# A change to a kernel

A Trainium2 kernel in raw Bass. Each change is traced through the code before it is run; then its result is given, and at the end why.

## The inputs

From the reference program:

~~~python
D_MODEL = 1024
BATCH = 1
SEQ = 512
DEPTH = 1
GRID_W = 64
CTX_LEN = 256
N_Q_HEADS = 8
N_KV_HEADS = 2
HEAD_DIM = 64
GROUP = N_Q_HEADS // N_KV_HEADS
ATTN_DIM = N_Q_HEADS * HEAD_DIM
KV_DIM = N_KV_HEADS * HEAD_DIM
CONV_DIM = D_MODEL - ATTN_DIM
MIX_DIM = ATTN_DIM + CONV_DIM
CONV_K = 3
OFF_K = ATTN_DIM
OFF_V = OFF_K + KV_DIM
OFF_B = OFF_V + KV_DIM
OFF_C = OFF_B + CONV_DIM
OFF_U = OFF_C + CONV_DIM
MIX_IN_DIM = OFF_U + CONV_DIM
D_FF = 2816
N_MOD = 9
ROPE_THETA = 10000.0
Q_BLOCK = 128
ATTN_SCALE = HEAD_DIM ** -0.5
EPS = 1e-6
D_MIX = D_MODEL
RET_HEADS = 4
RET_WIDTH = D_MIX // 2
RET_DK = RET_WIDTH // RET_HEADS
RET_DV = RET_WIDTH // RET_HEADS
GLA_HEADS = 4
GLA_WIDTH = D_MIX - RET_WIDTH
GLA_DV = GLA_WIDTH // GLA_HEADS
GLA_DK = GLA_DV // 2
GLA_RANK = 16
GLA_GATE_NORM = 16.0
CHUNK = 64
ROPE_BASE = 10000.0
N_KEYS = 128
N_EXPERTS = N_KEYS * N_KEYS
PEER_HEADS = 8
PEER_TOPK = 16
PEER_DQ = 256
PEER_BLOCK = 128
N_MOD_2 = 6
IN_COLS = sum(IN_SIZES)
def setup_inputs(seed=0):
    out = dict(first_inputs(seed))
    for name, value in second_inputs(seed + 1).items():
        if name != "x":
            out[name + "_2"] = value
    return out
def setup_inputs(seed=0):
    import zlib
    import numpy as np
    out = dict(_drawn_inputs(seed))
    spreads = {}
    factors = {'norm_ffn1': 4.836,
     'q_norm': 8.0,
     'k_norm': 8.0,
     'attn_out_norm': 3.888,
     'conv_out_norm': 3.896,
     'norm_ffn2': 5.283,
     'norm1_w_2': 5.11,
     'norm2_w_2': 4.561,
     'gla_gk_bias_f_2': 7.121,
     'gla_gk_bias_b_2': 7.716,
     'norm_f_w_2': 2.837}
    for name, (base, spread) in spreads.items():
        noise = np.random.default_rng([zlib.crc32(name.encode()), seed]).standard_normal(out[name].shape)
        drawn = base * np.exp(spread * noise) if base else spread * noise
        out[name] = __import__('jax').numpy.asarray(drawn.astype(out[name].dtype))
    for name, factor in factors.items():
        out[name] = (out[name] * factor).astype(out[name].dtype)
    return out
~~~

## The kernel

This version passes the check below. Parts that the changes do not touch are left out, as marked.

~~~python
from contextlib import ExitStack
import concourse.bass as bass
import numpy as np
from concourse import mybir
F32 = mybir.dt.float32
F32R = mybir.dt.float32r
U32 = mybir.dt.uint32
I32 = mybir.dt.int32
ALU = mybir.AluOpType
ACT = mybir.ActivationFunctionType
AX_X = mybir.AxisListType.X
ds = bass.ds
P = 128
D = 1024
# ... lines 15 to 17 left out
TC = T + C
# ... lines 19 to 23 left out
TILE = KD * P
SLOT = 4096
# ... lines 26 to 28 left out
MOD_COLS = 4 * P
# ... lines 30 to 37 left out
GLA_SCALE = 64 ** -0.5
CHUNK = 64
NCH = T // CHUNK
# ... lines 41 to 47 stand in the diff
for _name, _n in (("tokens", 6), ("ffn1_in", 44), ("ffn1_out", 16), ("q", 4), ("k", 1), ("v", 1), ("gb", 4), ("vT", 1),
                  ("gc", 4), ("u", 4), ("rope_q", 4), ("rope_k", 1), ("kdup", 2), ("scores", 32),
                  ("mix_out", 8), ("ffn2_in", 22), ("ffn2_out", 8), ("tokens2", 2), ("rq", 4), ("rk", 4),
                  ("rv", 8), ("rg", 4), ("gq", 2), ("gk", 2), ("gv", 8), ("gg", 4), ("lr", 1),
                  ("rope_r", 8), ("decay", 4), ("ret", 24), ("gla0", 9), ("gla1", 9), ("w_out", 8),
                  ("peer_q", 16), ("keys", 2), ("peer_s", 8), ("xb", 4), ("xtok", 4), ("rows", 2)):
    UNIT[_name] = _at
# ... lines 55 to 72 left out
ROWS = {}
# ... lines 74 to 82 left out
CONST = {}
# ... lines 84 to 89 left out
N_CONST = _at
# ... lines 91 to 97 left out
def constants():
    t = np.zeros((P, N_CONST), np.float32)
    def put(name, value):
        at, n = CONST[name]
# ... lines 102 to 140 left out
def build(nc, a, out):
    with ExitStack() as ctx:
        def sb(name, cols, dt=F32, parts=P):
            return ctx.enter_context(nc.sbuf_tensor(name, [parts, cols], dt))
        def sb_split(name, cols):
            at = -(-nc.sbuf_base // 32) * 32
# ... lines 147 to 149 left out
        def sem(name):
            return ctx.enter_context(nc.semaphore(name))
        acc = pb("acc", [P, 4, 512])
# ... lines 153 to 155 left out
        cst = sb("cst", N_CONST)
        resid = sb("resid", KD * TC)
        hid, hid_parts = sb_split("hid", 2 * KD * TC)
        wring, wring_parts = sb_split("wring", 2 * SLOT)
        modw = sb("modw", 2 * TILE)
        arena, arena_parts = sb_split("arena", 17148)
# ... lines 162 to 166 left out
        squares = sb("squares", 2 * TC)
        rstd = sb("rstd", TC)
        tmp = sb("tmp", TC)
# ... lines 170 to 174 left out
        modrows = sb("modrows", MOD_COLS)
        def c_(name, parts=P):
            at, n = CONST[name]
            return cst[0:parts, at:at + n]
        def v_(name, j=0, n=1):
            at = ROWS[name][0] + j
            return vec[:, at:at + n]
        ident, ones = c_("ident"), c_("ones")
# ... lines 183 to 205 left out
        def hi(at, *shape):
            n = int(np.prod(shape))
            v = hid[:, at:at + n]
            if len(shape) == 2:
                return v.rearrange("p (a b) -> p a b", a=shape[0])
            if len(shape) == 3:
                return v.rearrange("p (a b c) -> p a b c", a=shape[0], b=shape[1])
            return v
# ... lines 214 to 224 left out
        cos_pairs, sin_pairs = hi(0, T), hi(T, T)
# ... lines 226 to 228 left out
        gq = modw[:, 0:2 * T].rearrange("p (a t) -> p a t", a=2)
        lr = modw[0:32, 2 * T:2 * T + TC]
        dist, cos_halves, sin_halves = hi(0, N_DIST), hi(1152, T), hi(1664, T)
        DX, DC = hi(3072, 2, N_DX), hi(4864, 2, N_DC)
        la = hi(6144, 2 * 2, TC).rearrange("p (d a) t -> p d a t", d=2)
        retP = hi(9216, 2, T)
        gG, gE, gkt, gS = ar(6144, 2, TC), ar(7680, 2, TC), ar(9216, 2, T), ar(10240, 2, NCH, P)
        gla_decay = dec[:, 48:64].rearrange("p (a c) -> p a c", a=2)
# ... lines 237 to 260 stand in the diff
        tok_loaded, tok2_loaded = sem("tok_loaded"), sem("tok2_loaded")
        const_loaded, vec_loaded = sem("const_loaded"), sem("vec_loaded")
        dist_loaded, keys_loaded = sem("dist_loaded"), sem("keys_loaded")
        w_loaded = [sem(f"w_loaded{i}") for i in range(W_RING)]
        w_high, w_ready = sem("w_high"), sem("w_ready")
        f_loaded = [sem(f"f_loaded{i}") for i in range(2)]
# ... lines 267 to 273 stand in the diff
        rows_zeroed, vec_turned, vec_ready, cond_ready = sem("rows_zeroed"), sem("vec_turned"), sem("vec_ready"), sem("cond_ready")
        sq_ready, sq_used, rstd_ready = sem("sq_ready"), sem("sq_used"), sem("rstd_ready")
        h_scaled, h_ready, x1_ready = sem("h_scaled"), sem("h_ready"), sem("x1_ready")
        silu_ready = sem("silu_ready")
        dve_step, act_step = sem("dve_step"), sem("act_step")
        normed = sem("normed")
        copied = sem("copied")
        negmax_ready, exp_ready, prob_ready = sem("negmax_ready"), sem("exp_ready"), sem("prob_ready")
        probT_ready, probT_act, probT_dve = sem("probT_ready"), sem("probT_act"), sem("probT_dve")
        o_ready, o_copied = sem("o_ready"), sem("o_copied")
        mods_ready, conv_ready = sem("mods_ready"), sem("conv_ready")
        pairs_loaded, halves_loaded = sem("pairs_loaded"), sem("halves_loaded")
        decay_abs, decay_exp, la_ready, ln_ready = sem("decay_abs"), sem("decay_exp"), sem("la_ready"), sem("ln_ready")
        dist_arg, dist_exp, dist_done = sem("dist_arg"), sem("dist_exp"), sem("dist_done")
# ... lines 288 to 297 stand in the diff
        out_stored, inv_ready = sem("out_stored"), sem("inv_ready")
        block = ctx.enter_context(nc.Block())
        class Tally:
            def __init__(self):
                self.sq = self.job = self.step = 0
        def pairs(eng, steps, body, first=0):
            for s in range(first):
                body(s // 2, s % 2)
            if steps // 2 > first // 2:
                with eng.Fori(first // 2, steps // 2) as i:
# ... lines 308 to 311 left out
        def emptied(eng, u):
            eng.wait_ge(acc_free[u % 2], u // 2 + CREDIT)
        @block.tensor
        def _(pe):
# ... lines 316 to 381 left out
                nc.tensor.matmul(bank, c_("zero"), cst[:, 0:512], start=True, stop=True)
# ... lines 383 to 389 left out
            def ffn_in(name, width, halves, h_before, mods=False):
# ... lines 391 to 393 left out
                def step(i, blk):
                    for q in range(units):
                        sub, hf = q // halves, q % halves
                        u0 = base + q
# ... lines 398 to 421 left out
                def step(i, p):
                    pe.wait_ge(f_loaded[p], i * 32 + (uses * 128 + 32))
                    for hf in range(halves):
                        u0 = base + p * halves + hf
                        b = 2 * (u0 % 2)
                        pe.wait_ge(acc_free[u0 % 2], i * halves + (u0 // 2 + 1))
                        for f in range(FT):
                            mm = product(acc[:, b, 0:width], Wf[:, p, f, :],
                                         ff[:, f, hf * width:(hf + 1) * width], f, FT - 1)
                        mm.then_inc(acc_ready, 1)
                    if mods:
                        mod_later(p, i + OUT_HALVES // 2, 1, i * 32 + 16 * (2 * FT + p + 1), stage=2 if isinstance(i, int) else 0)
# ... lines 434 to 596 left out
            for d in range(2):
# ... lines 598 to 608 left out
                for pr in range(2):
                    for hh in range(2):
                        h, at = 2 * pr + hh, pr * P + hh * 64
# ... lines 612 to 615 left out
                for pr in range(2):
                    b = begin(base + 3 + pr)
                    for c in range(NCH):
                        rows = slice(64 * (c % 2), 64 * (c % 2) + 64)
                        for hh in range(2):
                            h, at = 2 * pr + hh, pr * P + hh * 64
# ... lines 622 to 625 left out
                def gla_out(h):
                    emptied(pe, base + 5 + h)
                    for r in range(4):
                        nc.tensor.matmul(banks[h][:, r * P:(r + 1) * P], gv[:, r, h * P:(h + 1) * P],
                                         gP[:, h % 2, r * P:(r + 1) * P], start=(d == 0 and r == 0), stop=False,
                                         skip_group_check=True)
# ... lines 632 to 673 left out
            for t in range(4):
# ... lines 675 to 679 left out
                mm.then_inc(acc_ready, 1)
            for t in range(4):
                b = begin(UNIT["xtok"] + t)
                for j in range(KD):
                    mm = nc.tensor.transpose(acc[:, b + j // 4, (j % 4) * P:(j % 4 + 1) * P], x_[:, j, t * P:(t + 1) * P], ident)
                mm.then_inc(acc_ready, 1)
            pe.wait_ge(rowsrc_ready, 16)
            for w in range(2):
                b = begin(UNIT["rows"] + w)
                for j in range(KD):
                    mm = nc.tensor.matmul(acc[:, b + j // 4, (j % 4) * P:(j % 4 + 1) * P], rowsrc[:, (w * KD + j), :],
                                          ident, start=True, stop=True)
# ... lines 692 to 714 stand in the diff
            def link(ins):
                n.step += 1
                ins.then_inc(act_step, 1)
                act.wait_ge(act_step, n.step)
            def run(o, i, func, **kw):
                return nc.scalar.activation(o, i, func, **kw)
            def unit(u):
                act.wait_ge(acc_ready, u + 1)
                return 2 * (u % 2)
            def wide(b, cols=1024):
                return acc[:, b:b + 2, :].rearrange("p a n -> p (a n)")[:, 0:cols]
# ... lines 726 to 764 left out
            def silus(name, width, halves, mods=False):
                base, s0, units = UNIT[name], TILE_OF[name], 2 * halves
                def step(i, w=None):
                    for q in range(units):
                        u0 = base + q
                        act.wait_ge(acc_ready, i * units + (u0 + 1))
                        run(sg[:, u0 % 2, 0:width], acc[:, 2 * (u0 % 2), 0:width], ACT.Silu).then_inc(silu_ready, 1)
                        if q % halves == halves - 1 and not (isinstance(i, int) and i == FT // 2 - 1):
                            for m in range(2):
                                high_part(s0 + W_RING + 2 * (q // halves) + m, i)
                        if mods:
                            group, source = i * 2 + (FIRST_GROUPS + (q + 1) // 2), w
                            if isinstance(i, int):
                                source = a["w_ada"] if group < ADA_GROUPS else a["w_mod_2"]
                            if source is a["w_mod_2"]:
                                group = group - ADA_GROUPS
                            mod_load(source, group, (q + 1) % 2, i * units + (FIRST_HALVES + q + 1))
# ... lines 782 to 795 left out
            at, rows = ROWS["conv_w"]
            act.dma_start(rows1[at:at + rows, :], a["conv_w"].rearrange("l k (j q) -> (l k j) q", q=P)).then_inc(vec_loaded, 16)
            for name in ("q_norm", "k_norm"):
                for hf in range(2):
                    at = ROWS[name][0]
# ... lines 801 to 835 left out
            def take(name, t, o, func=ACT.Copy, cols=T):
                u = UNIT[name] + t
                b = unit(u)
                src = acc[:, b, 0:T] if cols == T else acc[:, b:b + 2, 0:HALF]
                run(o, src, func).then_inc(acc_free[u % 2], 1)
# ... lines 841 to 890 left out
            def heads(j):
                act.wait_ge(o_copied, 8)
                return mixT[:, j, :]
# ... lines 894 to 972 left out
            for h in range(4):
                def head(j, h=h):
                    act.wait_ge(o_copied, 9 + h)
                    return rq[:, h, :]
# ... lines 977 to 1004 left out
            for h in range(4):
                def head(j, h=h):
                    act.wait_ge(o_copied, 13 + h)
                    return og[:, h, :]
                stat(1, T, head, 17 + h)
# ... lines 1010 to 1014 left out
            shift(4, hi512r, lo512, ADA_TILES + 3 * KD, T, 3)
            for t in range(16):
# ... lines 1017 to 1028 stand in the diff
            for w, dst in enumerate((g2row, nfrow)):
# ... lines 1030 to 1060 stand in the diff
            n = Tally()
            V = nc.vector
            def link(ins):
                n.step += 1
                ins.then_inc(dve_step, 1)
                dve.wait_ge(dve_step, n.step)
            def unit(u):
                dve.wait_ge(acc_ready, u + 1)
                return 2 * (u % 2)
            def free(ins, u):
                ins.then_inc(acc_free[u % 2], 1)
            def wide(b, cols=1024):
                return acc[:, b:b + 2, :].rearrange("p a n -> p (a n)")[:, 0:cols]
# ... lines 1074 to 1078 left out
            def scale(norm, high, low, part, t, tile):
                kinds = ((0, 0, T), (1, T, TC))[:1 if t == T else 2]
                for j in range(KD + 1):
                    if j < KD:
                        for c, lo, up_to in kinds:
                            ins = V.scalar_tensor_tensor(low[:, j, lo:up_to], x_[:, j, lo:up_to], gain[:, norm, j, c:c + 1], rstd[:, lo:up_to],
                                                         ALU.mult, ALU.mult)
                        ins.then_inc(h_scaled, 1)
                    if j >= 1:
                        dve.wait_ge(h_high, 8 * norm + j)
                        for c, lo, up_to in kinds:
                            ins = V.scalar_tensor_tensor(part[:, j - 1, lo:up_to], low[:, j - 1, lo:up_to],
# ... lines 1091 to 1095 left out
            def modulation(stage, first, last, gain_of, half_of):
# ... lines 1097 to 1100 left out
                for norm, name, tile in gain_of:
                    ins = V.scalar_tensor_tensor(gain[:, norm], mod[:, tile:tile + KD, :], 1.0,
# ... lines 1103 to 1110 left out
            def swiglu(name, width, sides, done, mods=False):
                units, base = 2 * sides, UNIT[name]
                def step(i):
                    for q in range(units):
                        u0 = base + q
                        sub, hf = q // sides, q % sides
                        dve.wait_ge(silu_ready, i * units + (done + q + 1))
                        free(V.tensor_tensor(arena[:, ds(i * 2 * width * sides + (sub * sides + hf) * width, width)],
                                             sg[:, u0 % 2, 0:width], acc[:, 2 * (u0 % 2) + 1, 0:width], ALU.mult), u0)
                        if mods and q % 2 == 1:
                            mod_rows(misc[:, :], i * 2 + (FIRST_GROUPS + q // 2))
# ... lines 1122 to 1124 left out
            def residual(name, sides, ffn, mods=False):
                base = UNIT[name]
                def step(i, p):
                    for hf in range(sides):
                        u0 = base + p * sides + hf
                        dve.wait_ge(acc_ready, i * 2 * sides + (u0 + 1))
                        at, b = 0, 2 * (u0 % 2)
                        parts = [(0, 0, T)] if sides == 1 else [(0, 0, HALF)] if hf == 0 else [(0, HALF, T), (1, T, TC)]
                        for kind, lo, hi_ in parts:
                            x1 = resid[:, ds(i * 2 * TC + (p * TC + lo), hi_ - lo)]
                            ins = V.scalar_tensor_tensor(x1, acc[:, b, at:at + hi_ - lo],
                                                         halfg[:, ds(i * 4 + (16 * ffn + 2 * p + kind), 1)], x1,
                                                         ALU.mult, ALU.add)
                            at += hi_ - lo
                        free(ins, u0)
                    if mods and p == 1:
                        mod_rows(misc[:, :], i + OUT_HALVES // 2)
# ... lines 1142 to 1266 left out
            def take(name, t, o, src):
                u = UNIT[name] + t
                b = unit(u)
                free(V.tensor_copy(o, src(b)), u)
# ... lines 1271 to 1318 left out
            for d in range(2):
# ... lines 1320 to 1344 left out
                for pr in range(2):
# ... lines 1346 to 1349 left out
                    else:
                        ins = V.tensor_tensor(gE[:, pr, :], gG[:, pr, :], la[:, d, pr, :], ALU.subtract)
# ... lines 1352 to 1361 left out
                for pr in range(2):
                    u = base + 3 + pr
                    b = unit(u)
                    for i in range(NCH - 1):
                        c = order[i]
                        ins = V.scalar_tensor_tensor(gS[:, pr, order[i + 1], :], gS[:, pr, c, :], gla_decay[:, pr, c:c + 1],
# ... lines 1368 to 1390 left out
            scale(4, hi512r, lo512, lo512r, T, ADA_TILES + 3 * KD)
            for t in range(1, 16, 2):
                take("peer_q", t, pq[:, t, :], lambda b: acc[:, b, :])
            for g in range(2):
                take("keys", g, kTr[:, 8 * g:8 * g + 8, :], lambda b: wide(b).rearrange("p (j n) -> p j n", j=8))
            for g in range(2):
                emptied(dve, UNIT["keys"] + g)
            for w in range(2):
# ... lines 1399 to 1498 stand in the diff
            def low_part(s, turn=0):
                pool.wait_ge(w_high, turn * W_RING + (s + 1))
                p, cols = s % W_RING, 32 if s == TILE_OF["w_out"] - 1 else P
                nc.gpsimd.tensor_tensor(Wlor[:, p, :, 0:cols], Wlo[:, p, :, 0:cols], Whir[:, p, :, 0:cols],
                                        ALU.subtract).then_inc(w_ready, 1)
            rounds = (TILE_OF["w_out"] - 1) // W_RING
            with pool.Fori(0, rounds) as turn:
                for s in range(W_RING):
# ... lines 1507 to 1534 stand in the diff
            def features(w):
                return w.rearrange("(k p) n -> p k n", p=P)
            def tile_load(s, w, col, cols=P, free=None):
                if free is None:
                    free = TILE_FREE[s]
                if not isinstance(free, int) or free > 0:
                    sp.wait_ge(acc_ready, free)
                sp.dma_start(Wlo[:, s % W_RING, :, 0:cols], features(w)[:, :, ds(col, cols)]).then_inc(w_loaded[s % W_RING], 16)
            def stage_load(stage, w):
                n = w.shape[1]
                for col in range(0, n, P):
                    tile_load(TILE_OF[stage] + col // P, w, col, min(P, n - col))
            def ffn_in(name, w, halves):
                s0 = TILE_OF[name]
                def step(i):
                    for f in range(2):
                        for m in range(2):
                            s = s0 + 2 * f + m
                            free = TILE_FREE[s] if isinstance(i, int) else i * 2 * halves + (UNIT[name] + (f - 1) * halves)
                            tile_load(s, w, i * 256 + (f * P + m * FF), free=free)
# ... lines 1555 to 1558 left out
                def step(i, p):
                    it = i * 2 + p
                    if isinstance(i, int):
                        sp.wait_ge(acc_ready, UNIT[name])
                    else:
                        sp.wait_ge(acc_ready, it * units + (UNIT[name] - units))
                    for m in range(2):
                        f = slice(11 * m, 11 * m + 11)
                        sp.dma_start(Wf[:, p, f, :], w.rearrange("(f p) n -> p f n", p=P)[:, f, ds(it * P, P)]).then_inc(f_loaded[p], 16)
# ... lines 1568 to 1572 left out
            for name in ("c", "c_ctx", "norm_ffn1", "norm_mix", "attn_out_norm", "conv_out_norm", "norm_ffn2",
                         "final_norm", "c_2", "c_ctx_2", "norm1_w_2", "norm2_w_2", "norm_f_w_2",
                         "gla_gk_bias_f_2", "gla_gk_bias_b_2"):
                at, rows = ROWS[name]
# ... lines 1577 to 1587 left out
            for r in range(2):
                sp.dma_start(tok2[:, r, :], a["ctx_2"][0][r * P:(r + 1) * P, :]).then_inc(tok2_loaded, 16)
# ... lines 1590 to 1592 left out
            sp.wait_ge(acc_ready, UNIT["rope_r"])
            sp.dma_start(hid[:, 1152:1152 + 2 * T], a["rope"][:, 2 * T:4 * T]).then_inc(halves_loaded, 16)
            sp.dma_start(dist, a["dist"]).then_inc(dist_loaded, 16)
            stage_load("w_out", a["w_out_2"][0])
            sp.wait_ge(acc_ready, UNIT["w_out"] + 1)
            for m, name in enumerate(("peer_k1_2", "peer_k2_2")):
                sp.dma_start(knat.rearrange("p (h m) n -> p h m n", m=2)[:, :, m, :],
                             a[name][0].rearrange("h n d -> n h d")).then_inc(keys_loaded, 16)
# ... lines 1601 to 1607 stand in the diff
    from concourse.bass_utils import run_bass_kernel_spmd
    nc = bacc.Bacc("TRN2", target_bir_lowering=False, num_devices=1)
    arrays, aps = {}, {}
# ... lines 1611 to 1614 left out
    out = nc.dram_tensor("out", (1, T, D), F32, kind="ExternalOutput").ap()
# ... lines 1616 to 1618 left out
~~~

## The check

Each version is built for the chip and then run in the instruction-level simulator with its race detector on. The run must end, and the outputs must be finite and agree with the reference within bounds. A version can fail by a data race, a semaphore race, a deadlock, NaN or inf, wrong values, a read of memory that it has not written, or a refusal by the build. The simulator fills memory that was never written with NaN and refuses most reads of bytes that still belong to an earlier tile.

## Change 1, to the kernel above

~~~diff
--- before.py
+++ after.py
@@ -41,7 +41,10 @@
 GATE_NORM = 16.0
 PEER_H, PEER_K, N_KEYS = 8, 16, 128
 SLOTS = PEER_H * PEER_K
-RING = 8
+N_HEADS = 4 * PEER_H
+N_PICKS = N_HEADS * PEER_K
+BATCH = 4
+SEARCH_PARTS = 14
 CREDIT = 2
 UNIT = {}
 _at = 0
@@ -237,24 +240,27 @@
         gkd, gkd_tok, gqz, gP = hi(0, 2, TC), hi(1536, 6, 256), hi(3072, 4, T), hi(5120, 2, T)
         og = hi(10240, 4, T)
         pq, s_all, xb = ar(0, 16, T), ar(8192, 4, 2048), ar(0, 4, D)
-        down = wring[:, :].rearrange("p (s n) -> p s n", s=RING)
-        up = [arena[:, 4096 + D * i:4096 + D * (i + 1)] for i in range(4)] + [hid[:, 6144 + D * i:6144 + D * (i + 1)] for i in range(4)]
+        down = [wring[:, D * i:D * (i + 1)] for i in range(8)] + [arena[:, 4096 + D * i:4096 + D * (i + 1)] for i in range(4)]
+        up = ([modw[:, D * i:D * (i + 1)] for i in range(2)] + [hid[:, 4096 + D * i:4096 + D * (i + 1)] for i in range(6)]
+              + [resid[:, D * i:D * (i + 1)] for i in range(2, 6)])
+        N_DOWN, N_UP, LEAD = len(down), len(up), 8
         knat, kTr = hi(4096, 16, P), modw[:, 0:2048].rearrange("p (a n) -> p a n", a=16)
         xtok = hi(0, 4, D)
-        diag, rowsrc = hi(4096, 16, P), hi(4096, 16, P)
+        rowsrc = hi(4096, 16, P)
+        diag = ([squares[:, 1024 + P * i:1024 + P * (i + 1)] for i in range(4)] + [modrows[:, P * i:P * (i + 1)] for i in range(4)]
+                + [tmp[:, P * i:P * (i + 1)] for i in range(4)])
+        N_DIAG = len(diag)
         g2row, nfrow = resid[:, 0:D], resid[:, D:2 * D]
-        junk, fin = resid[:, 2 * D:3 * D], resid[:, 3 * D:4 * D]
         idx_all = squares[:, 0:512].bitcast(U32)
         g_all = squares[:, 512:1024]
         def pm(at, n):
             return hid[:, 10240 + at:10240 + at + n]
-        s_cur, s_less = pm(0, 256), pm(256, 256)
+        s_less = pm(256, 256)
         onehot = pm(512, 512)
         key_top, key_at = pm(1024, 32), pm(1056, 32).bitcast(U32)
         key_no, chosen = pm(1088, 32), pm(1120, 32)
         cand_at, cand_half = pm(1152, 16).bitcast(U32), pm(1168, 32).bitcast(U32)
         cand_no = pm(1200, 32)
-        stage = [pm(1232 + 16 * i, 16).bitcast(U32) for i in range(2)]
         p_top, p_exp, p_dot, p_act, p_w = (pm(1264 + 16 * i, 16) for i in range(5))
         p_neg, p_sum, p_inv, p_ssq, p_std, p_rstd = (pm(1344 + i, 1) for i in range(6))
         cand, cand_less = pm(1360, 256), pm(1616, 256)
@@ -267,7 +273,6 @@
         h_high, y_high, y_ready = sem("h_high"), sem("y_high"), sem("y_ready")
         mod_loaded = sem("mod_loaded")
         first_loaded = [sem(f"first_loaded{i}") for i in range(FIRST_HALVES)]
-        pool_go = sem("pool_go")
         mod_half_done, modrows_ready, mod_turned = sem("mod_half_done"), sem("modrows_ready"), sem("mod_turned")
         acc_ready = sem("acc_ready")
         acc_free = [sem(f"acc_free{i}") for i in range(2)]
@@ -288,10 +293,10 @@
         gla_arg, gla_exp, gla_kd, gla_qk = sem("gla_arg"), sem("gla_exp"), sem("gla_kd"), sem("gla_qk")
         gla_states, gla_o = sem("gla_states"), sem("gla_o")
         rowsrc_ready, tile_read, tile_done = sem("rowsrc_ready"), sem("tile_read"), sem("tile_done")
-        down_loaded = [sem(f"down_loaded{i}") for i in range(RING)]
-        up_loaded = [sem(f"up_loaded{i}") for i in range(RING)]
-        idx_ready, stage_ready = sem("idx_ready"), sem("stage_ready")
-        top_ready, p_exp_ready, topk_step, dve_go = sem("top_ready"), sem("p_exp_ready"), sem("topk_step"), sem("dve_go")
+        down_loaded = [sem(f"down_loaded{i}") for i in range(N_DOWN)]
+        up_loaded = [sem(f"up_loaded{i}") for i in range(N_UP)]
+        idx_ready = sem("idx_ready")
+        top_ready, p_exp_ready, topk_step = sem("top_ready"), sem("p_exp_ready"), sem("topk_step")
         dots_done, gelu_ready, weights_ready = sem("dots_done"), sem("gelu_ready"), sem("weights_ready")
         diag_ready, up_used = sem("diag_ready"), sem("up_used")
         ssq_ready, fstd_ready, fin_ready = sem("ssq_ready"), sem("fstd_ready"), sem("fin_ready")
@@ -692,23 +697,18 @@
                 mm.then_inc(acc_ready, 1)
             emptied(pe, UNIT["rows"])
             emptied(pe, UNIT["rows"] + 1)
-            for t in range(4):
-                b = 2 * (t % 2)
+            def weighted(n):
+                b, at = 2 * (n // SLOTS % 2), n % SLOTS
+                pe.wait_ge(diag_ready, n + 1)
+                pe.wait_ge(up_loaded[n % N_UP], 16 * (n // N_UP + 1))
+                for hf in range(2):
+                    mm = nc.tensor.matmul(acc[:, b + hf, :], diag[n % N_DIAG], up[n % N_UP][:, hf * 512:(hf + 1) * 512],
+                                          start=(at == 0), stop=(at == SLOTS - 1))
+                mm.then_inc(up_used, 1)
+            for t in range(4):
                 pe.wait_ge(tile_read, t + 1)
-                for hf in range(2):
-                    nc.tensor.matmul(acc[:, b + hf, :], c_("zero"), cst[:, 0:512], start=True, stop=False, skip_group_check=True)
-                with pe.Fori(0, PEER_H) as h:
-                    i = h + t * PEER_H
-                    for k in range(PEER_K):
-                        pe.wait_ge(diag_ready, i * PEER_K + (k + 1))
-                        pe.wait_ge(up_loaded[k % RING], i * 32 + (16 * (k // RING) + 16))
-                        for hf in range(2):
-                            mm = nc.tensor.matmul(acc[:, b + hf, :], diag[:, k, :], up[k % RING][:, hf * 512:(hf + 1) * 512],
-                                                  start=False, stop=False, skip_group_check=True)
-                        mm.then_inc(up_used, 1)
-                for hf in range(2):
-                    mm = nc.tensor.matmul(acc[:, b + hf, :], c_("zero"), cst[:, 0:512], start=False, stop=True, skip_group_check=True)
-                mm.then_inc(tile_done, 1)
+                for n in range(t * SLOTS, (t + 1) * SLOTS):
+                    weighted(n)
         @block.scalar
         def _(act):
             n = Tally()
@@ -1017,12 +1017,12 @@
                 if t % 2 == 0:
                     take("peer_q", t, pq[:, t, :])
                 ahead(TILE_OF["peer_q"] + t)
-            for u0 in range(0, 8, 2):
+            for u0 in range(8):
                 u = UNIT["peer_s"] + u0
                 b = unit(u)
-                run(s_all[:, u0 // 2, 0:1024], wide(b), ACT.Copy).then_inc(acc_free[u % 2], 1)
+                run(s_all[:, u0 // 2, 1024 * (u0 % 2):1024 * (u0 % 2) + 1024], wide(b), ACT.Copy).then_inc(acc_free[u % 2], 1)
             for name, dst in (("xb", xb), ("xtok", xtok)):
-                for t in range(0, 4, 2):
+                for t in range(4):
                     u = UNIT[name] + t
                     b = unit(u)
                     run(dst[:, t, :], wide(b), ACT.Copy).then_inc(acc_free[u % 2], 1)
@@ -1030,31 +1030,32 @@
                 u = UNIT["rows"] + w
                 b = unit(u)
                 run(dst, wide(b), ACT.Copy).then_inc(acc_free[u % 2], 1)
-            def softmax_exp(count):
-                act.wait_ge(top_ready, count)
+            def softmax_exp(i):
+                act.wait_ge(top_ready, i + 1)
                 run(p_exp, p_top, ACT.Exp, bias=p_neg, accum_out=p_sum).then_inc(p_exp_ready, 1)
-            def expert_weights(i):
-                act.wait_ge(dots_done, (i + 1) * PEER_K + RING)
-                run(p_act, p_dot, ACT.Gelu).then_inc(gelu_ready, 1)
-                act.wait_ge(weights_ready, i + 1)
-                for k in range(PEER_K):
-                    act.wait_ge(up_used, i * PEER_K + (k + 1))
-                    run(diag[:, k, :], ident, ACT.Copy, scale=p_w[:, k:k + 1]).then_inc(diag_ready, 1)
-            def expert_heads(first, last):
-                with act.Fori(first, last) as i:
-                    softmax_exp(i + 2)
-                    expert_weights(i)
+            def expert_weights(i, b):
+                part = slice(b * BATCH, (b + 1) * BATCH)
+                first = i * PEER_K + b * BATCH
+                act.wait_ge(dots_done, first + BATCH)
+                run(p_act[:, part], p_dot[:, part], ACT.Gelu).then_inc(gelu_ready, 1)
+                act.wait_ge(weights_ready, first // BATCH + 1)
+                for n in range(first, first + BATCH):
+                    if n >= N_DIAG:
+                        act.wait_ge(up_used, n - N_DIAG + 1)
+                    run(diag[n % N_DIAG], ident, ACT.Copy, scale=p_w[:, n % PEER_K:n % PEER_K + 1]).then_inc(diag_ready, 1)
             def final_std(t):
                 act.wait_ge(ssq_ready, t + 1)
                 run(p_std, p_ssq, ACT.Sqrt, scale=1.0 / D, bias=c_("eps")).then_inc(fstd_ready, 1)
+            softmax_exp(0)
             softmax_exp(1)
-            for t in range(4):
-                first = t * PEER_H
-                expert_heads(first, first + 1)
-                if t:
-                    final_std(t - 1)
-                expert_heads(first + 1, first + PEER_H - (t == 3))
-            expert_weights(4 * PEER_H - 1)
+            for i in range(N_HEADS):
+                for b in range(3):
+                    expert_weights(i, b)
+                if i + 2 < N_HEADS:
+                    softmax_exp(i + 2)
+                expert_weights(i, 3)
+                if i % PEER_H == 1 and i > PEER_H:
+                    final_std(i // PEER_H - 1)
             final_std(3)
         @block.vector
         def _(dve):
@@ -1399,100 +1400,183 @@
                 for j in range(KD):
                     col = mod[:, ADA_TILES + 5 * KD + j, 0:1] if w == 0 else v_("norm_f_w_2", j)
                     V.tensor_scalar(rowsrc[:, w * KD + j, :], ones, col, None, ALU.mult).then_inc(rowsrc_ready, 1)
-            for u0 in range(1, 8, 2):
-                take("peer_s", u0, s_all[:, u0 // 2, 1024:2048], wide)
-            TOPK_STEPS = 14
-            def topk(i):
-                done = [0]
-                def step(ins):
-                    done[0] += 1
-                    ins.then_inc(topk_step, 1)
-                    dve.wait_ge(topk_step, i * TOPK_STEPS + done[0])
-                    dve.sem_inc(dve_go, 1)
-                side = [slice(0, P), slice(P, 2 * P)]
-                step(V.tensor_copy(s_cur, arena[:, ds(i * 256 + 8192, 256)]))
+            def tops(i, part):
+                dve.wait_ge(topk_step, i * SEARCH_PARTS + part)
+            def side(i, m):
+                at = i % PEER_H * 256 + m * P
+                return s_all[:, i // PEER_H, at:at + P]
+            def side_less(m):
+                return s_less[:, m * P:(m + 1) * P]
+            def best_keys(i):
                 for m in range(2):
-                    ins = V.max(key_top[:, 16 * m:16 * m + 8], s_cur[:, side[m]])
-                step(ins)
+                    ins = V.max(key_top[:, 16 * m:16 * m + 8], side(i, m))
+                ins.then_inc(topk_step, 1)
+            def without_best_keys(i):
+                tops(i, 1)
                 for m in range(2):
-                    V.max_index(key_at[:, 16 * m:16 * m + 8], key_top[:, 16 * m:16 * m + 8], s_cur[:, side[m]])
-                    ins = V.match_replace(s_less[:, side[m]], key_top[:, 16 * m:16 * m + 8], s_cur[:, side[m]], -3e38)
-                step(ins)
+                    V.max_index(key_at[:, 16 * m:16 * m + 8], key_top[:, 16 * m:16 * m + 8], side(i, m))
+                    ins = V.match_replace(side_less(m), key_top[:, 16 * m:16 * m + 8], side(i, m), -3e38)
+                ins.then_inc(topk_step, 1)
+            def next_keys(i):
+                tops(i, 2)
                 for m in range(2):
-                    ins = V.max(key_top[:, 16 * m + 8:16 * m + 16], s_less[:, side[m]])
-                step(ins)
+                    ins = V.max(key_top[:, 16 * m + 8:16 * m + 16], side_less(m))
+                ins.then_inc(topk_step, 1)
+            def candidates(i):
+                tops(i, 3)
                 for m in range(2):
-                    V.max_index(key_at[:, 16 * m + 8:16 * m + 16], key_top[:, 16 * m + 8:16 * m + 16], s_less[:, side[m]])
-                step(V.tensor_tensor(cand.rearrange("p (a b) -> p a b", a=16), key_top[:, 0:16].unsqueeze(2).to_broadcast([P, 16, 16]),
-                                     key_top[:, 16:32].unsqueeze(1).to_broadcast([P, 16, 16]), ALU.add))
+                    V.max_index(key_at[:, 16 * m + 8:16 * m + 16], key_top[:, 16 * m + 8:16 * m + 16], side_less(m))
+                V.tensor_tensor(cand.rearrange("p (a b) -> p a b", a=16), key_top[:, 0:16].unsqueeze(2).to_broadcast([P, 16, 16]),
+                                key_top[:, 16:32].unsqueeze(1).to_broadcast([P, 16, 16]), ALU.add).then_inc(topk_step, 1)
+            def best_pairs(i):
+                tops(i, 4)
                 V.tensor_copy(key_no, key_at)
-                step(V.max(p_top[:, 0:8], cand))
+                V.max(p_top[:, 0:8], cand).then_inc(topk_step, 1)
+            def without_best_pairs(i):
+                tops(i, 5)
                 V.max_index(cand_at[:, 0:8], p_top[:, 0:8], cand)
-                step(V.match_replace(cand_less, p_top[:, 0:8], cand, -3e38))
-                step(V.max(p_top[:, 8:16], cand_less))
-                V.tensor_scalar(p_neg, p_top[:, 0:1], -1.0, None, ALU.mult).then_inc(top_ready, 1)
-                step(V.max_index(cand_at[:, 8:16], p_top[:, 8:16], cand_less))
+                V.match_replace(cand_less, p_top[:, 0:8], cand, -3e38).then_inc(topk_step, 1)
+            def next_pairs(i):
+                tops(i, 6)
+                V.tensor_scalar(p_neg, p_top[:, 0:1], -1.0, None, ALU.mult)
+                V.max(p_top[:, 8:16], cand_less).then_inc(top_ready, 1)
+                dve.sem_inc(topk_step, 1)
+            def places(i):
+                dve.wait_ge(top_ready, i + 1)
+                V.max_index(cand_at[:, 8:16], p_top[:, 8:16], cand_less).then_inc(topk_step, 1)
+            def halves_of_places(i):
+                tops(i, 8)
                 V.tensor_scalar(cand_half[:, 0:16], cand_at, 4, None, ALU.logical_shift_right)
-                step(V.tensor_scalar(cand_half[:, 16:32], cand_at, 15, None, ALU.bitwise_and))
-                step(V.tensor_copy(cand_no, cand_half))
-                pick = onehot.rearrange("p (k j) -> p k j", k=32)
-                step(V.tensor_tensor(pick, cand_no.unsqueeze(2).to_broadcast([P, 32, 16]),
-                                     c_("iota16").unsqueeze(1).to_broadcast([P, 32, 16]), ALU.is_equal))
+                V.tensor_scalar(cand_half[:, 16:32], cand_at, 15, None, ALU.bitwise_and).then_inc(topk_step, 1)
+            def numbers_of_places(i):
+                tops(i, 9)
+                V.tensor_copy(cand_no, cand_half).then_inc(topk_step, 1)
+            pick = onehot.rearrange("p (k j) -> p k j", k=32)
+            def one_hots(i):
+                tops(i, 10)
+                V.tensor_tensor(pick, cand_no.unsqueeze(2).to_broadcast([P, 32, 16]),
+                                c_("iota16").unsqueeze(1).to_broadcast([P, 32, 16]), ALU.is_equal).then_inc(topk_step, 1)
+            def picked_keys(i):
+                tops(i, 11)
                 for m in range(2):
                     half = pick[:, 16 * m:16 * m + 16, :]
                     ins = V.tensor_tensor(half, half, key_no[:, 16 * m:16 * m + 16].unsqueeze(1).to_broadcast([P, 16, 16]), ALU.mult)
-                step(ins)
-                step(V.tensor_reduce(chosen, pick, AX_X, ALU.add))
-                V.scalar_tensor_tensor(idx_all[:, ds(i * PEER_K, PEER_K)], chosen[:, 0:16], float(N_KEYS), chosen[:, 16:32],
+                ins.then_inc(topk_step, 1)
+            def key_numbers(i):
+                tops(i, 12)
+                V.tensor_reduce(chosen, pick, AX_X, ALU.add).then_inc(topk_step, 1)
+            def expert_numbers(i):
+                tops(i, 13)
+                V.scalar_tensor_tensor(idx_all[:, i * PEER_K:(i + 1) * PEER_K], chosen[:, 0:16], float(N_KEYS), chosen[:, 16:32],
                                        ALU.mult, ALU.add).then_inc(idx_ready, 1)
-                assert done[0] == TOPK_STEPS
+                dve.sem_inc(topk_step, 1)
             def softmax(i):
                 dve.wait_ge(p_exp_ready, i + 1)
-                dve.sem_inc(dve_go, 1)
                 V.reciprocal(p_inv, p_sum).then_inc(inv_ready, 1)
                 dve.wait_ge(inv_ready, i + 1)
-                V.tensor_scalar(g_all[:, ds(i * PEER_K, PEER_K)], p_exp, p_inv, None, ALU.mult)
-            def dots(t, i):
-                for s in range(PEER_K):
-                    dve.wait_ge(down_loaded[s % RING], i * 32 + 16 * (s // RING + 1))
-                    V.scalar_tensor_tensor(down[:, s % RING, :], down[:, s % RING, :], 1.0, xb[:, t, :], ALU.mult, ALU.mult,
-                                           accum_out=p_dot[:, s:s + 1]).then_inc(dots_done, 1)
-            def weights(i):
-                dve.wait_ge(gelu_ready, i + 1)
-                V.tensor_tensor(p_w, p_act, g_all[:, ds(i * PEER_K, PEER_K)], ALU.mult).then_inc(weights_ready, 1)
+                V.tensor_scalar(g_all[:, i * PEER_K:(i + 1) * PEER_K], p_exp, p_inv, None, ALU.mult)
+            def first_search(i):
+                best_keys(i)
+                without_best_keys(i)
+                next_keys(i)
+                candidates(i)
+                best_pairs(i)
+                without_best_pairs(i)
+                next_pairs(i)
+                places(i)
+                halves_of_places(i)
+                numbers_of_places(i)
+                one_hots(i)
+                picked_keys(i)
+                key_numbers(i)
+                expert_numbers(i)
+            def dot(i, s):
+                n = i * PEER_K + s
+                rows = down[n % N_DOWN]
+                dve.wait_ge(down_loaded[n % N_DOWN], 16 * (n // N_DOWN + 1))
+                V.scalar_tensor_tensor(rows, rows, 1.0, xb[:, i // PEER_H, :], ALU.mult, ALU.mult,
+                                       accum_out=p_dot[:, s:s + 1]).then_inc(dots_done, 1)
+            def weights(i, b):
+                part = slice(b * BATCH, (b + 1) * BATCH)
+                dve.wait_ge(gelu_ready, i * (PEER_K // BATCH) + b + 1)
+                V.tensor_tensor(p_w[:, part], p_act[:, part], g_all[:, i * PEER_K + b * BATCH:i * PEER_K + (b + 1) * BATCH],
+                                ALU.mult).then_inc(weights_ready, 1)
             def finish(t):
+                sum_, res = xb[:, t, :], xtok[:, t, :]
                 dve.wait_ge(tile_done, t + 1)
-                if t:
-                    dve.wait_ge(out_stored, t * 16)
-                V.tensor_tensor(fin, acc[:, 2 * (t % 2):2 * (t % 2) + 2, :].rearrange("p a n -> p (a n)"), g2row,
+                V.tensor_tensor(sum_, acc[:, 2 * (t % 2):2 * (t % 2) + 2, :].rearrange("p a n -> p (a n)"), g2row,
                                 ALU.mult).then_inc(tile_read, 1)
                 dve.wait_ge(tile_read, CREDIT + t + 1)
-                link(V.tensor_tensor(fin, fin, xtok[:, t, :], ALU.add))
-                V.scalar_tensor_tensor(junk, fin, 1.0, fin, ALU.mult, ALU.mult, accum_out=p_ssq).then_inc(ssq_ready, 1)
+                link(V.tensor_tensor(res, res, sum_, ALU.add))
+                V.scalar_tensor_tensor(sum_, res, 1.0, res, ALU.mult, ALU.mult, accum_out=p_ssq).then_inc(ssq_ready, 1)
                 dve.wait_ge(fstd_ready, t + 1)
                 link(V.reciprocal(p_rstd, p_std))
-                V.scalar_tensor_tensor(fin, fin, p_rstd, nfrow, ALU.mult, ALU.mult).then_inc(fin_ready, 1)
-            def heads(t, first, last):
-                with dve.Fori(t * PEER_H + first, t * PEER_H + last) as i:
-                    topk(i + 1)
-                    dots(t, i)
-                    softmax(i + 1)
-                    weights(i)
+                V.scalar_tensor_tensor(res, res, p_rstd, nfrow, ALU.mult, ALU.mult).then_inc(fin_ready, 1)
+            def head(i):
+                j = i + 2
+                more = j < N_HEADS
+                dot(i, 0)
+                if more:
+                    best_keys(j)
+                dot(i, 1)
+                if more:
+                    without_best_keys(j)
+                dot(i, 2)
+                if more:
+                    next_keys(j)
+                dot(i, 3)
+                if more:
+                    candidates(j)
+                weights(i, 0)
+                dot(i, 4)
+                if more:
+                    best_pairs(j)
+                dot(i, 5)
+                if more:
+                    without_best_pairs(j)
+                dot(i, 6)
+                if more:
+                    next_pairs(j)
+                dot(i, 7)
+                if more:
+                    places(j)
+                weights(i, 1)
+                dot(i, 8)
+                if more:
+                    halves_of_places(j)
+                dot(i, 9)
+                if more:
+                    numbers_of_places(j)
+                dot(i, 10)
+                if more:
+                    one_hots(j)
+                dot(i, 11)
+                if more:
+                    picked_keys(j)
+                weights(i, 2)
+                dot(i, 12)
+                if more:
+                    key_numbers(j)
+                dot(i, 13)
+                if more:
+                    expert_numbers(j)
+                dot(i, 14)
+                if more:
+                    softmax(j)
+                dot(i, 15)
+                weights(i, 3)
             emptied(dve, UNIT["peer_s"])
-            topk(0)
-            for name, dst in (("xb", xb), ("xtok", xtok)):
-                for t in range(1, 4, 2):
-                    take(name, t, dst[:, t, :], wide)
+            emptied(dve, UNIT["peer_s"] + 1)
+            first_search(0)
+            softmax(0)
+            first_search(1)
+            softmax(1)
             for w in range(2):
                 emptied(dve, UNIT["rows"] + w)
-            softmax(0)
-            for t in range(4):
-                heads(t, 0, 1)
-                if t:
-                    finish(t - 1)
-                heads(t, 1, PEER_H - (t == 3))
-            dots(3, 4 * PEER_H - 1)
-            weights(4 * PEER_H - 1)
+            for i in range(N_HEADS):
+                head(i)
+                if i % PEER_H == 1 and i > PEER_H:
+                    finish(i // PEER_H - 1)
             finish(3)
         @block.gpsimd
         def _(pool):
@@ -1507,28 +1591,27 @@
                     low_part(s, turn)
             for s in range(rounds * W_RING, N_TILES):
                 low_part(s)
-            pool.sem_inc(dots_done, RING)
-            pool.sem_inc(up_used, PEER_K)
-            with pool.Fori(0, 2 * PEER_H) as pair:
-                for p in range(2):
-                    i = pair * 2 + p
-                    pool.wait_ge(idx_ready, i + 1)
-                    pool.sem_inc(pool_go, 1)
-                    nc.gpsimd.tensor_copy(stage[p], idx_all[:, ds(i * PEER_K, PEER_K)]).then_inc(stage_ready, 1)
-                    pool.wait_ge(stage_ready, i + 1)
-                    pool.sem_inc(pool_go, 1)
-                    for s in range(PEER_K):
-                        pool.wait_ge(dots_done, i * PEER_K + (s + 1))
-                        pool.sem_inc(pool_go, 1)
-                        nc.gpsimd.indirect_dma_start(down[:, s % RING, :], None, a["peer_down_2"][0],
-                                                     bass.IndirectOffsetOnAxis(ap=stage[p][:, s:s + 1], axis=0)
-                                                     ).then_inc(down_loaded[s % RING], 16)
-                    for s in range(PEER_K):
-                        pool.wait_ge(up_used, i * PEER_K + (s + RING + 1))
-                        pool.sem_inc(pool_go, 1)
-                        nc.gpsimd.indirect_dma_start(up[s % RING], None, a["peer_up_2"][0],
-                                                     bass.IndirectOffsetOnAxis(ap=stage[p][:, s:s + 1], axis=0)
-                                                     ).then_inc(up_loaded[s % RING], 16)
+            def gather_down(n):
+                if n % PEER_K == 0:
+                    pool.wait_ge(idx_ready, n // PEER_K + 1)
+                if n >= N_DOWN:
+                    pool.wait_ge(dots_done, n - N_DOWN + 1)
+                nc.gpsimd.indirect_dma_start(down[n % N_DOWN], None, a["peer_down_2"][0],
+                                             bass.IndirectOffsetOnAxis(ap=idx_all[:, n:n + 1], axis=0)
+                                             ).then_inc(down_loaded[n % N_DOWN], 16)
+            def gather_up(n):
+                if n >= N_UP:
+                    pool.wait_ge(up_used, n - N_UP + 1)
+                nc.gpsimd.indirect_dma_start(up[n % N_UP], None, a["peer_up_2"][0],
+                                             bass.IndirectOffsetOnAxis(ap=idx_all[:, n:n + 1], axis=0)
+                                             ).then_inc(up_loaded[n % N_UP], 16)
+            for n in range(LEAD):
+                gather_down(n)
+            pool.wait_ge(acc_ready, UNIT["rows"] + 2)
+            for n in range(N_PICKS):
+                if n + LEAD < N_PICKS:
+                    gather_down(n + LEAD)
+                gather_up(n)
         @block.sync
         def _(sp):
             sp.sem_inc(tile_read, CREDIT)
@@ -1601,7 +1684,7 @@
             stage_load("peer_q", a["peer_w_q_2"][0])
             for t in range(4):
                 sp.wait_ge(fin_ready, t + 1)
-                sp.dma_start(out[0][t * P:(t + 1) * P, :], fin).then_inc(out_stored, 16)
+                sp.dma_start(out[0][t * P:(t + 1) * P, :], xtok[:, t, :]).then_inc(out_stored, 16)
             sp.wait_ge(out_stored, 4 * 16)
 def kernel(**inputs):
     import concourse.bacc as bacc
~~~

### Trace

1. The diff, hunk by hunk.
   - Constants: `RING` goes; `N_HEADS` = 32, `N_PICKS` = 512, `BATCH` = 4 and `SEARCH_PARTS` = 14 come.
   - Buffers: `down` has 12 slots (wring, arena), `up` 12 (modw, hid, resid), `diag` 12 (squares, modrows, tmp). `fin`, `junk`, `s_cur` and `stage` go.
   - Semaphores: `pool_go`, `dve_go` and `stage_ready` go; the slot semaphores grow from 8 to 12 each.
   - TensorE: the `Fori` with zero matmuls becomes unrolled `weighted(n)`.
   - ScalarE: it takes all `peer_s`, `xb` and `xtok` units, and works in batches of 4.
   - VectorE: the search is split into 14 parts, two heads ahead, between dots. `finish` works in `xb`/`xtok`.
   - GpSimd: static gathers straight from `idx_all`, with `LEAD` = 8.
   - Sync: the store reads `xtok[:, t, :]`.

2. Do the new buffers fit and stay apart? `xtok = hi(0, 4, D)`, `halves_loaded` into `hid[:, 1152:1152 + 2 * T]` and `cos_halves` at 1152, `sin_halves` at 1664 give T = 512. `tokens2` of two 128-row tiles gives C = 256, so TC = 768, and KD = 8. `resid` has 6144 columns; `up[8..11]` take 2048 to 6144, beside `g2row` and `nfrow` at 0 to 2048. `hid` has 12288; `up[2..7]` take 4096 to 10240, and `pm` starts at 10240. `modw` has 2048, exactly `up[0..1]`. `squares` has 1536: indices 0 to 512, gates to 1024, four diagonals to 1536. `modrows` has 512 and `tmp` 768. `down[8..11]` take arena 4096 to 8192, between `xb` and `s_all`. No overlap.

3. Can a gather land on bytes still in use? `rowsrc` (hid 4096 to 6144), `kTr` (modw), `pq` (arena) and the resid input of the transposes are all read by TensorE no later than unit `rows` + 1. `pool.wait_ge(acc_ready, UNIT["rows"] + 2)` precedes the first `gather_up` and the first use of `down[8]`. Matmuls complete in program order by the Trainium skill's TensorE page, so this closes. The first eight `down` gathers go to wring after `idx_ready` 1, which follows the emptied `peer_s` units and hence the weight matmuls.

4. Search ordering on VectorE. `best_keys(0)` gives `topk_step` 1, and `without_best_keys` waits for 1. Parts 2 to 6 each wait on their predecessor. `next_pairs` waits for 6, increments `top_ready`, and `dve.sem_inc(topk_step, 1)` makes 7. `places` waits on `top_ready` and makes 8. Parts 9 to 13 follow, and `expert_numbers` makes 14 by another `sem_inc`. Does the `sem_inc`, not a completion signal, stand in for the `max` result? No: `places` waits on `top_ready`, which is attached to the `max` itself. The last head, 31, waits for 31*14+13 = 447. These counts hold.

5. Shared small buffers. `p_top` is rewritten by `best_pairs(j)` after `softmax(j-1)` waited for `p_exp_ready`. `p_exp` is overwritten only after `top_ready` of the next head, issued after the gate write. `p_dot[:, part]` of head i is read by Gelu before `weights(i, b)` passes its `gelu_ready` wait, and the next head's dots come later. `p_w` is rewritten only after the next head's Gelu, behind the diagonal copies in ScalarE's FIFO. All close.

6. Rings. For n = 0, `diag[0]` needs no wait; n = 12 waits `up_used` 1; n = 511 waits 500. `gather_up(12)` waits `up_used` 1, and `gather_down(12)` waits `dots_done` 1. Load waits are 16*(n//12+1), which is 16 at n = 0 and 688 at n = 511, against 43 uses of slot 7. Counts agree.

7. Does the lookahead itself deadlock? `softmax(j)` in `head(i)` needs ScalarE past `expert_weights(i, 2)`, hence `up_used` 16i. That needs `gather_up(16i-1)`, behind `gather_down(16i+7)`, which needs `dots_done` 16i-4 and `idx_ready` i+1. `idx_ready` i+1 was given two heads earlier and the dots are done. No cycle here.

8. The tile end on TensorE. The removed block ended in `mm.then_inc(tile_done, 1)`. What replaces it? `weighted(n)` ends in `mm.then_inc(up_used, 1)`, and the loop is only `pe.wait_ge(tile_read, t + 1)` followed by `weighted(n)` for 128 picks. Neither contains `tile_done`, and no other added line increments it.

9. Does something still wait on it? `finish(t)` keeps `dve.wait_ge(tile_done, t + 1)`. Could an increment sit in a left-out line? The earlier version made one increment per tile and waited for t+1, so an extra one elsewhere would have let `finish` read unfinished sums. The declaration stays, but the printed producer is gone.

10. Following the run. `finish(0)` comes after `head(9)`, since `i % PEER_H == 1 and i > PEER_H` first holds at 9. VectorE waits there for `tile_done` 1 with the value at 0. ScalarE reaches `final_std(0)` after head 9 and waits `ssq_ready` 1, which `finish(0)` would give. TensorE computes the picks up to 159 and then waits on `diag_ready` 161. GpSimd stops on `dots_done`, which stays at 160. Sync waits on `fin_ready` 1. All five queues stand still.

11. Remaining places. The accumulation flags are sound: `start=(at == 0)` is the first matmul in each bank, each `hf` has its own bank, and the two tiles use banks 0-1 and 2-3. `s_all` halves are all written by ScalarE, and both `emptied` waits cover units 0 and 1 before `first_search(0)`; heads 8 onward are covered by the emptied `rows` units. Writing `res` in `xtok` and storing from there is ordered by `fin_ready`. No earlier race or refused operand was found.

12. Weighing. The missing `tile_done` increment is met on every schedule at `finish(0)`, before any output row is stored. The buffers, rings and search counts before that point close. The forecast is a hang with VectorE waiting on `tile_done`.

Verdict before the run: it deadlocks (chance of passing: 3 in 100).

### Result

The version deadlocked.

~~~text
DeadlockException: Deadlock detected!
simulate(): machine quiescent with 20 timeline(s) still parked — deadlock:
  core 0 I-12762: parked on SemWait { wait: SyncWait { sync_type: semaphore, id: 174, ant_name: Some("tile_done"), wait_mode: sem_ge_imm, wait_value: Some(1), wait_reg: None }, receive_overhead_ns: 7 }
  core 0 I-15996: parked on SemWait { wait: SyncWait { sync_type: semaphore, id: 203, ant_name: Some("dots_done"), wait_mode: sem_ge_imm, wait_value: Some(161), wait_reg: None }, receive_overhead_ns: 8 }
  core 0 I-19147: parked on SemWait { wait: SyncWait { sync_type: semaphore, id: 210, ant_name: Some("fin_ready"), wait_mode: sem_ge_imm, wait_value: Some(1), wait_reg: None }, receive_overhead_ns: 0 }
[cut]
~~~

## Trying a fix

Steps 8 to 10 already found it: tile_done at 1 is the wait of finish(0), and no printed line increments it. dots_done at 161 is gather_down(172), and fin_ready at 1 is the first store. The message is cut. up_used already counts each tile's matmuls.

~~~diff
--- before.py
+++ after.py
@@ -1504,5 +1504,5 @@
             def finish(t):
                 sum_, res = xb[:, t, :], xtok[:, t, :]
-                dve.wait_ge(tile_done, t + 1)
+                dve.wait_ge(up_used, (t + 1) * SLOTS)
                 V.tensor_tensor(sum_, acc[:, 2 * (t % 2):2 * (t % 2) + 2, :].rearrange("p a n -> p (a n)"), g2row,
                                 ALU.mult).then_inc(tile_read, 1)
~~~

Each pick increments up_used once, on its second matmul, so 128, 256, 384 and 512 mark the finished tiles; matmuls complete in order, so both banks are covered. finish(0) follows head 9, whose diagonals already cover pick 127. Later increments come from TensorE behind the counted ones, so they do not race. tile_read still guards bank reuse. The main risk is a hidden fault in finish or the later tiles, which never ran in full; their printed ordering closes. Chance of passing: 86 in 100.

The patched version passed the check.

The run confirms that counting `up_used` releases `finish` for all four tiles and that no second fault appears in the simulator; the patched version was not run on a chip. The patch cures the fault. It adds no further order, since each wait names just the tile's last pick, and gives up nothing of the change. The declaration of `tile_done` stays, with no printed use; deleting it would only tidy.

## Why change 1 failed

The rule comes from the code: a wait needs an increment that can still arrive. The passing kernel gave one `tile_done` increment per tile, on the closing zero matmul.

The new count is exact because the old extra `pool.sem_inc(up_used, PEER_K)` is gone. Each increment sits on the second matmul of a pick, and the Trainium skill's TensorE page says that matmuls complete in program order.

On a chip. The failing version would hang too: the engine waits on a semaphore that nothing raises.

The trace in hindsight. Steps 8 to 10 decided the case, and they hold. The TensorE and ScalarE parks in step 10 agree with the code, but are not among the printed lines of the message.

Step 9 inferred that left-out lines hold no further `tile_done` increment; the first run confirms it as far as the first wait. The patched version keeps the buffers, rings and search order closed in steps 2 to 7, so the simulator accepts them; this settles nothing for a chip.

To carry over. When a rewritten loop drops a closing block that carried a semaphore increment, search every engine for waits on that semaphore. Either restore the increment at the end of the new loop, or move each wait to a count the new loop really makes, checking whether starting credits offset that count, as they once did for `up_used`.
